# A change to a kernel

A Trainium2 kernel in Tile. Each change is traced through the code before it is run; then its result is given, and at the end why.

## The inputs

From the reference program:

~~~python
D_MODEL = 1024
BATCH = 1
SEQ = 1024
DEPTH = 1
DEC_BATCH = 1
DEC_SEQ = 32
PAST_LEN = 128
CHUNK = 64
MIX_WIDTH = D_MODEL
SB_WIDTH = MIX_WIDTH // 2
SB_HEADS = 8
SB_HEAD_DIM = SB_WIDTH // SB_HEADS
SB_BLOCK = 128
SB_SCALE = SB_HEAD_DIM ** -0.5
GLA_WIDTH = MIX_WIDTH - SB_WIDTH
GLA_HEADS = 4
GLA_KEY_WIDTH = GLA_WIDTH // 2
GLA_HEAD_K = GLA_KEY_WIDTH // GLA_HEADS
GLA_HEAD_V = GLA_WIDTH // GLA_HEADS
GLA_SCALE = GLA_HEAD_K ** -0.5
GATE_RANK = 16
GATE_TAU = 16.0
D_FF = ((8 * D_MODEL // 3 + 127) // 128) * 128
IN_WIDTH = 3 * SB_WIDTH + 2 * GLA_KEY_WIDTH + 2 * GLA_WIDTH + GATE_RANK
EPS = 1e-6
kernel_name = 'hymba_stickbreak_gla_macaron_stream_step'
_drawn_inputs = setup_inputs
def setup_inputs(seed: int = 0) -> dict:
    key = jax.random.key(seed)
    ks = jax.random.split(key, 32)
    def nrm(k, shape, scale):
        return jax.random.normal(k, shape, jnp.float32) * scale
    def gain(k, n):
        return 1.0 + nrm(k, (DEPTH, n), 0.05)
    return {
        'x_prompt': nrm(ks[0], (BATCH, SEQ, D_MODEL), 1.0),
        'x_sample': nrm(ks[1], (DEC_BATCH, DEC_SEQ, D_MODEL), 1.0),
        'cache_sb_k': nrm(ks[2], (DEPTH, DEC_BATCH, PAST_LEN, SB_HEADS, SB_HEAD_DIM), 1.0),
        'cache_sb_v': nrm(ks[3], (DEPTH, DEC_BATCH, PAST_LEN, SB_HEADS, SB_HEAD_DIM), 1.0),
        'state_gla': nrm(ks[4], (DEPTH, DEC_BATCH, GLA_HEADS, GLA_HEAD_K, GLA_HEAD_V), 0.5),
        'g_ffn1': gain(ks[5], D_MODEL),
        'w_ffn1_gate': nrm(ks[6], (DEPTH, D_MODEL, D_FF), D_MODEL ** -0.5),
        'w_ffn1_up': nrm(ks[7], (DEPTH, D_MODEL, D_FF), D_MODEL ** -0.5),
        'w_ffn1_down': nrm(ks[8], (DEPTH, D_FF, D_MODEL), D_FF ** -0.5),
        'g_mix': gain(ks[9], D_MODEL),
        'w_in': nrm(ks[10], (DEPTH, D_MODEL, IN_WIDTH), D_MODEL ** -0.5),
        'w_gate_up': nrm(ks[11], (DEPTH, GATE_RANK, GLA_KEY_WIDTH), GATE_RANK ** -0.5),
        'b_gate': nrm(ks[12], (DEPTH, GLA_KEY_WIDTH), 0.1),
        'g_q': gain(ks[13], SB_HEAD_DIM),
        'g_k': gain(ks[14], SB_HEAD_DIM),
        'g_sb_out': gain(ks[15], SB_HEAD_DIM),
        'g_gla_out': gain(ks[16], GLA_HEAD_V),
        'w_out': nrm(ks[17], (DEPTH, MIX_WIDTH, D_MODEL), MIX_WIDTH ** -0.5),
        'g_ffn2': gain(ks[18], D_MODEL),
        'w_ffn2_gate': nrm(ks[19], (DEPTH, D_MODEL, D_FF), D_MODEL ** -0.5),
        'w_ffn2_up': nrm(ks[20], (DEPTH, D_MODEL, D_FF), D_MODEL ** -0.5),
        'w_ffn2_down': nrm(ks[21], (DEPTH, D_FF, D_MODEL), D_FF ** -0.5),
        'g_final': gain(ks[22], D_MODEL),
    }
def setup_inputs(seed=0):
    import zlib
    import numpy as np
    out = dict(_drawn_inputs(seed))
    spreads = {}
    factors = {'g_q': 4.388, 'g_gla_out': 3.283, 'g_ffn2': 3.679}
    for name, (base, spread) in spreads.items():
        noise = np.random.default_rng([zlib.crc32(name.encode()), seed]).standard_normal(out[name].shape)
        drawn = base * np.exp(spread * noise) if base else spread * noise
        out[name] = __import__('jax').numpy.asarray(drawn.astype(out[name].dtype))
    for name, factor in factors.items():
        out[name] = (out[name] * factor).astype(out[name].dtype)
    return out
~~~

## The kernel

This version passes the check below. Parts that the changes do not touch are left out, as marked.

~~~python
from contextlib import ExitStack
import numpy as np
import concourse.bass as bass
import concourse.tile as tile
from concourse import mybir
F32 = mybir.dt.float32
F32R = mybir.dt.float32r
AF = mybir.ActivationFunctionType
ALU = mybir.AluOpType
PSUM = bass.MemoryType.PSUM
P = 128
D = 1024
KT = 8
FT = 22
SEQ = 1024
DEC = 32
PAST = 128
NB = SEQ // P
NR = SEQ + DEC
CW = 352
# ... lines 21 to 28 left out
        self.S, self.now, self.at = S, 0, {}
# ... lines 30 to 59 left out
        self.S, self.jobs, self.bufs = S, jobs, bufs
# ... lines 61 to 71 left out
def split_to(S, hi, lo, src, pool=False):
# ... lines 73 to 84 left out
    nc.vector.scalar_tensor_tensor(t, v, S.eps, t, op0=ALU.add, op1=ALU.mult)
    nc.vector.scalar_tensor_tensor(y, t, -3.0, y, op0=ALU.add, op1=ALU.mult)
def norm_stat(S, cols, last=False):
# ... lines 88 to 90 left out
    st = S.ps.tile([P, CW], F32, name="st", tag="acc")[:, :n]
# ... lines 92 to 100 left out
    nc.tensor.matmul(st, S.ones_d, acc, start=True, stop=not last)
    if last:
        nc.tensor.matmul(st, S.ones_d, sq, start=False, stop=True)
    y, t = new("rs_y", "rsy", 1), new("rs_t", "rst", 1)
    nc.scalar.activation(y, st, AF.Abs_reciprocal_sqrt, bias=S.eps)
# ... lines 106 to 110 left out
    nc.vector.scalar_tensor_tensor(t, st, S.eps, t, op0=ALU.add, op1=ALU.mult)
# ... lines 112 to 121 left out
SW = 264
HALF = 2 * SW
# ... lines 124 to 137 left out
class Halves:
    def __init__(self, S, g, pe):
        self.S, self.g, self.pe = S, g, pe
        self.acc, self.st, self.y = {}, {}, {}
    def square(self, j, d):
        S, nc = self.S, self.S.nc
        x = S.x[d][:, ss(j)]
        if d == 0:
            if j in self.pe:
                self.st[j] = S.ps.tile([P, 2, 512], F32, name="st", tag="acc")[:, 0, :SW]
# ... lines 148 to 157 left out
    def rms(self, j):
        S, nc = self.S, self.S.nc
        if j in self.pe:
            st = self.st[j]
        else:
            st = S.ps.tile([P, 2, 512], F32, name="st", tag="acc")[:, 0, :SW]
# ... lines 164 to 168 left out
        nc.scalar.activation(y, st, AF.Abs_reciprocal_sqrt, bias=S.eps)
# ... lines 170 to 172 left out
        S, nc = self.S, self.S.nc
# ... lines 174 to 180 left out
        S, nc = self.S, self.S.nc
# ... lines 182 to 198 left out
class Rows:
    BLOCKS = [(0, P, 0, 0), (P, P, 0, 1), (2 * P, P, 1, 0), (3 * P, P, 1, 1), (4 * P, P, 1, 2), (5 * P, P, 2, 0), (6 * P, P, 2, 1)]
# ... lines 201 to 203 left out
        self.S, self.src = S, src
        self.at = [pool.tile([P, D], F32, name=f"rows{n}") for n in range(len(self.BLOCKS))]
# ... lines 206 to 208 left out
    def load(self, *blocks):
        for n in blocks:
            r0, rows, _, _ = self.BLOCKS[n]
            self.S.nc.sync.dma_start(self.at[n][:rows], self.src[r0 : r0 + rows])
    def total(self, n, vector=False):
        nc = self.S.nc
        _, rows, g, c = self.BLOCKS[n]
# ... lines 216 to 221 left out
        S, nc, n = self.S, self.S.nc, 3 if g < 2 else 2
# ... lines 223 to 232 left out
    def turn(self, j, bank):
        S = self.S
        for b, n in enumerate(self.QUARTERS[j]):
            _, _, g, c = self.BLOCKS[n]
            rows = P if b < 2 else SW - 2 * P + 8 * j
# ... lines 238 to 241 left out
        self.S = S
        self.src = [wg[0], wu[0], wg[1], wu[1]]
        self.raw, self.w, self.ps = {}, {}, {}
    def load(self, i):
        S = self.S
# ... lines 247 to 250 left out
        S, nc = self.S, self.S.nc
# ... lines 252 to 262 left out
        S = self.S
# ... lines 264 to 274 left out
        S, nc = self.S, self.S.nc
# ... lines 276 to 285 left out
        S = self.S
# ... lines 287 to 289 left out
        S, nc = self.S, self.S.nc
# ... lines 291 to 305 left out
class Step:
    def __init__(self, S, w, i, gate):
        self.S, self.src, self.i, self.gate = S, (w[2 * i], w[2 * i + 1]), i, gate
# ... lines 309 to 312 left out
        S = self.S
# ... lines 314 to 322 left out
        S, nc = self.S, self.S.nc
# ... lines 324 to 348 left out
    def product(self, p):
        S, nc = self.S, self.S.nc
        wn, bn, role = PRODUCTS[p]
        fresh = role not in self.acc
# ... lines 353 to 363 left out
    def after(self, p):
        S, nc = self.S, self.S.nc
        A = {r: t[:, :, :SW] for r, t in self.acc.items()}
        two = lambda t: t.rearrange("p (s n) -> p s n", s=2)
# ... lines 368 to 388 left out
    def out(self, q, u, ps):
        S, nc = self.S, self.S.nc
        two = lambda t: t.rearrange("p (s n) -> p s n", s=2)
# ... lines 392 to 429 left out
        S = self.S
        S.n_kept = getattr(S, "n_kept", 0) + 1
# ... lines 432 to 451 left out
def first_pair(S, H, R, done, op, steps):
# ... lines 453 to 456 left out
    ahead = Ahead()
# ... lines 458 to 552 left out
def gate_up(S, H, op, steps, among, between, tail, xd, chores, R=None):
# ... lines 554 to 556 left out
    E = mybir.EngineType
# ... lines 558 to 564 left out
    for j in range(4) if R is None else ():
        for n, i in enumerate((0, 1, 2, 3) if j < 3 else (0, 2, 1, 3)):
# ... lines 567 to 590 left out
    for t in range(N):
        for n, p in enumerate(ORDER if t else FIRST):
# ... lines 593 to 609 left out
            if t == N - 1:
                tail(p, xd)
# ... lines 612 to 614 left out
PLAIN = (0, 1, 18, 19, 20, 21)
SPLIT = (18, 19)
class DownStep:
    def __init__(self, D, g, m):
        self.D, self.S, self.g, self.m = D, D.S, g, m
        self.odd = m % 2
    def first(self, raw, k):
        S, nc = self.S, self.S.nc
# ... lines 623 to 635 left out
        S, nc = self.S, self.S.nc
# ... lines 637 to 645 left out
    def emit(self, between):
        S, nc = self.S, self.S.nc
# ... lines 648 to 651 left out
        for n, p in enumerate(ORDER):
            wn, bn, role = PRODUCTS[p]
            fresh = role not in acc
            if fresh:
                acc[role] = S.ps.tile([P, 2, 512], F32, name="pd_" + role, tag="acc")
            t, w = acc[role], self.W[wn]
            for s in range(2):
                for k in range(2):
                    b = self.D.part(self.g, n, k)
                    for i, (u, v) in enumerate(((0, 0), (0, 1), (1, 0))):
                        nc.tensor.matmul(
                            t[:, s, :SW], w[:, u, k * P : k * P + P], b[:, v, ss(s)],
                            start=fresh and k == 0 and i == 0, stop=k == 1 and i == 2, skip_group_check=not fresh,
                        )
            ps = t[:, :, :SW]
            if p == 1:
                c1 = new("s1")
                nc.scalar.activation(c1, ps, AF.Copy, scale=0.5)
# ... lines 670 to 681 left out
class Down:
    def __init__(self, S, wd, done=None):
        self.S, self.src, self.done = S, wd, done
# ... lines 685 to 691 left out
        self.tiles = S.h[:4] + S.XX[:2]
# ... lines 693 to 697 left out
    def load_part(self, g, n):
        for k, i in enumerate(PAIRS[g]):
            self.S.nc.sync.dma_start(self.part(g, n, k).bitcast(F32), self.S.parts[i - 1, n])
# ... lines 701 to 727 left out
    def strassen(self, xd):
        S = self.S
        last = len(PAIRS) - 1
        todo = [(lambda n=n: self.plain_tile(n)) for n in range(12)]
        at = {}
        for n, fn in enumerate(todo):
            at[12 + n // 4, n % 4 * 2] = fn
        for j, key in enumerate(((13, 1), (15, 0), (15, 1), (15, 2), (15, 3))):
            at[key] = lambda j=j: self.plain_slab(j)
        E = mybir.EngineType
        with S.tc.manual_schedule(engines={E.PE, E.DVE, E.Activation, E.Pool, E.SP}):
            for i, st in enumerate(self.steps):
                def between(n):
# ... lines 741 to 752 left out
                    if st.g < last and n % 2 == 0 and 4 * (n // 2) + st.m < 7:
                        self.load_part(st.g + 1, 4 * (n // 2) + st.m)
# ... lines 755 to 757 left out
                st.emit(between)
# ... lines 759 to 763 left out
        S = self.S
# ... lines 765 to 771 left out
    def plain_slab(self, j):
        S = self.S
# ... lines 774 to 781 left out
        self.ws.append(w)
    def plain(self, after, cols):
        S, nc = self.S, self.S.nc
        n = len(PLAIN)
        for c, r in enumerate(cols):
            for d in range(KT):
                pd = S.ps.tile([P, CW], F32, name="pd", tag="acc")[:, : r.stop - r.start]
# ... lines 789 to 796 left out
def run(items, filler=()):
    total, cost = sum(w for w, _ in items), sum(c for c, _ in filler)
    filler = list(filler)
    done = spent = n = 0
    for w, fn in items:
# ... lines 802 to 809 left out
def proj(S, src, cb, load=load_halves):
    nc = S.nc
    hold = {}
    def one(c, k):
        def go():
            if "w" not in hold:
                hold["w"] = load(S, src, S.wp, "w")
            if k == 0:
                hold[c] = S.ps.tile([P, CW], F32, name="pj", tag="acc")
            mm3(nc, hold[c], hold["w"], slice(k * P, k * P + P), S.h[k], cs(c), k == 0, k == KT - 1)
            if k == KT - 1:
                cb(c, hold.pop(c))
        return 3, go
# ... lines 823 to 825 left out
def rsqrt_now(S, st, groups):
# ... lines 827 to 830 left out
    nc.vector.tensor_copy(v[:, : n - groups], st[:, : n - groups])
    nc.vector.tensor_copy(v[:DEC, n - groups :], st[:DEC, n - groups : n])
# ... lines 833 to 839 left out
def rsqrt(S, st, groups):
# ... lines 841 to 844 left out
    nc.vector.tensor_scalar_add(v[:, : n - groups], st[:, : n - groups], EPS)
    nc.vector.tensor_scalar_add(v[:DEC, n - groups :], st[:DEC, n - groups : n], EPS)
# ... lines 847 to 849 left out
def means(S, sq, ones, groups, put, root=None):
    nc = S.nc
    hold = {}
    def some(b0):
        def go():
            if b0 == 0:
                hold["sq"] = sq()
                hold["st"] = S.pst.tile([P, CW], F32, name="st", tag="st")
            for b in range(b0, b0 + 3):
                n = P if b < NB else DEC
                out = hold["st"][:n, groups * b : groups * b + groups]
                nc.tensor.matmul(out, hold["sq"][:, b * P : b * P + n], ones[:, :: P // groups], start=True, stop=True)
            if b0 == 6:
                put((root or rsqrt)(S, hold["st"], groups))
        return 2, go
    return [some(b0) for b0 in (0, 3, 6)]
def spread_in(items, at, step, more):
    for n, x in enumerate(more):
        items.insert(at + n * (step + 1), x)
class Norm:
    def __init__(self, S, t, ones, groups, g):
        self.S, self.t, self.ones, self.groups, self.g = S, t, ones, groups, g
    def stat(self, now=False):
        S = self.S
# ... lines 874 to 877 left out
        def put(r):
            self.r = r
            if self.groups > 1:
                f = P // self.groups
                wide = lambda t, r: (t.rearrange("p b (g f) -> p b g f", f=f), r.unsqueeze(3).broadcast_to([*r.shape, f]))
                spread = lambda t, r: S.nc.gpsimd.tensor_copy(*wide(t, r))
                if now:
                    spread = lambda t, r: S.nc.scalar.activation(*wide(t, r), AF.Copy, scale=-0.5)
                big = S.nbuf[1] if S.nbuf else S.big.tile([P, SEQ], F32, name="nR", tag="b")
                self.r = big[:, :SEQ].rearrange("p (b f) -> p b f", f=P)
                self.last = S.tmp.tile([DEC, 1, P], F32, name="nL", tag="nL", bufs=1)
                spread(self.r, r[:, :NB])
                spread(self.last, r[:DEC, NB:])
        return means(S, square, self.ones, self.groups, put, rsqrt_now if now else None)
    def apply(self):
        return [(2, lambda b0=b0, nb=nb: self.some(b0, nb)) for b0, nb in ((0, 4), (4, 4), (NB, 1))]
    def some(self, b0, nb):
        S, nc, t = self.S, self.S.nc, self.t
        ps = S.ptr.tile([P, 4, P], F32, name="tr", tag="tr")
        rows = P if b0 < NB else DEC
        for b in range(nb):
            if self.groups == 1:
                r = self.r[:rows, b0 + b].broadcast_to([rows, P])
            else:
                r = self.r[:, b0 + b] if b0 < NB else self.last[:, 0]
            nc.tensor.transpose(ps[:, b, :rows], r, S.ident[:rows, :rows])
        w = nb * P if b0 < NB else DEC
        tb = t[:, b0 * P : b0 * P + w]
        nc.vector.scalar_tensor_tensor(tb, tb, self.g, ps.rearrange("p b t -> p (b t)")[:, :w], op0=ALU.mult, op1=ALU.mult)
def square_buf(S):
    return S.nbuf[0] if S.nbuf else S.big.tile([P, NR], F32, name="sqb", tag="f", bufs=2)
def rows_of(S, src, put):
    nc = S.nc
    def four(b0):
        def go():
            ps = S.ptr.tile([P, 4, P], F32, name="tr", tag="tr")
            for b in range(4):
                nc.tensor.transpose(ps[:, b], src()[:, (b0 + b) * P : (b0 + b + 1) * P], S.ident)
            put(b0, P, ps)
        return 3, go
    def last():
        ps = S.ptr.tile([P, 4, P], F32, name="tr", tag="tr")
        nc.tensor.transpose(ps[:DEC, 0], src()[:, SEQ:NR], S.ident)
        put(NB, DEC, ps[:DEC, 0:1])
    return [four(0), four(4), (1, last)]
HS = [slice(0, 64), slice(64, 128)]
def gla_lowrank(S, A, G):
# ... lines 925 to 930 left out
    def one(c):
        def go():
            ps = S.ps.tile([P, CW], F32, name="plr", tag="acc")
            for k in range(KT):
                for a in range(2):
                    nc.tensor.matmul(ps[:32], w[:, k], S.h[k][:, a, cs(c)], start=(k == 0 and a == 0), stop=(k == KT - 1 and a == 1))
            nc.scalar.activation(G.lr[:, cs(c)], ps[:32], AF.Copy)
        return 16, go
    return [one(c) for c in range(NCH)]
def gla_qk(S, A, hp):
    nc = S.nc
    qg, kg = S.x[4 + 2 * hp], S.x[5 + 2 * hp]
    win, load = (A["win2"], load_halves) if hp else (A["win"], load_split)
    q = proj(S, win[12 + hp], lambda c, ps: nc.scalar.activation(qg[:, cs(c)], ps, AF.Copy, scale=0.125), load)
    k = proj(S, win[14 + hp], lambda c, ps: nc.vector.tensor_copy(kg[:, cs(c)], ps), load)
    return q, k
def gla_v(S, A, hp, vs):
    nc = S.nc
    def put(h):
        def cb(c, ps):
            if c == 0:
                vs.append(S.stage.tile([P, NR], F32, name="vs", tag="kf" if h == 0 else "vf"))
            nc.scalar.activation(vs[h][:, cs(c)], ps, AF.Copy)
        return cb
    return [proj(S, A["win2"][16 + 2 * hp + h], put(h)) for h in range(2)]
def gla_items(S, A, G, hp, vs):
    nc = S.nc
    qg, kg = S.x[4 + 2 * hp], S.x[5 + 2 * hp]
    E = lambda name: G.e.tile([P, NR], F32, name=name, tag="E")
    items = []
    T = Ctx()
    T.X = {}
    def logits(c):
        def go():
            if c == 0:
                T.B = G.one.tile([P, NR], F32, name="B", tag="B")
                T.a = E("absl")
            ps = S.pst.tile([P, CW], F32, name="plg", tag="st")
            nc.tensor.matmul(ps, G.wgu[:, hp * P : hp * P + P], G.lr[:, cs(c)], start=True, stop=True)
            nc.scalar.activation(T.a[:, cs(c)], ps, AF.Abs, bias=G.bg[:, hp : hp + 1])
            nc.vector.tensor_scalar(T.B[:, cs(c)], ps, G.bg[:, hp : hp + 1], 0.0, op0=ALU.add, op1=ALU.min)
            if c == NCH - 1:
                nc.scalar.activation(T.a, T.a, AF.Exp, scale=-1.0)
                nc.scalar.activation(T.a, T.a, AF.Ln, bias=1.0)
                nc.vector.tensor_sub(T.B, T.B, T.a)
                nc.vector.tensor_tensor_scan(T.B, G.reset, T.B, 0.0, op0=ALU.mult, op1=ALU.add)
                T.M = {6: level_operand(6), 5: level_operand(5)}
        return go
    def clear():
        T.AT = [G.one.tile([P, NB + 1, P], F32, name=f"AT{h}", tag=f"AT{h}") for h in range(2)]
        for h in range(2):
            nc.gpsimd.memset(T.AT[h], 0.0)
    blk = lambda t, n, half: t[:, :n].rearrange("p (b two h) -> p b two h", two=2, h=half)
    def level_operand(lv):
        half = 1 << lv
        n = SEQ if lv >= 5 else NR
        M = E("M")
        b4, m4, q4, k4 = (blk(t, n, half) for t in (T.B, M, qg, kg))
        ref = b4[:, :, 0, half - 1 : half].broadcast_to([P, n // (2 * half), half])
        nc.vector.tensor_sub(m4[:, :, 1], b4[:, :, 1], ref)
        nc.vector.tensor_sub(m4[:, :, 0], ref, b4[:, :, 0])
        nc.scalar.activation(M[:, :n], M[:, :n], AF.Exp, scale=1.0 / 16)
        nc.vector.tensor_mul(m4[:, :, 0], m4[:, :, 0], k4[:, :, 0])
        nc.vector.tensor_mul(m4[:, :, 1], m4[:, :, 1], q4[:, :, 1])
        return M
    def ahead(lv):
        if lv >= 0:
# ... lines 998 to 1033 stand in the diff
        mask = G.masks[:rows, mask, :w]
        if lv is not None:
# ... lines 1036 to 1053 stand in the diff
                elif lv == 3:
                    products(1)
                else:
                    products(0)
                    carry()
        return go
    def products(lv):
        pr = E("pr")
        n = NR
        if lv is None:
            nc.vector.tensor_mul(pr, qg, kg)
        elif lv == 1:
            m4 = blk(T.M[1], NR, 2)
            for i in range(2):
                o = pr[:, i * NR // 2 : (i + 1) * NR // 2].rearrange("p (b t) -> p b t", t=2)
                nc.vector.tensor_mul(o, m4[:, :, 1], m4[:, :, 0, i : i + 1].broadcast_to([P, NR // 4, 2]))
        else:
            n = NR // 2
            b4, q4, k4 = (blk(t, NR, 1) for t in (T.B, qg, kg))
            o = pr[:, :n].unsqueeze(2)
            nc.vector.tensor_sub(o, b4[:, :, 1], b4[:, :, 0])
            nc.scalar.activation(pr[:, :n], pr[:, :n], AF.Exp, scale=1.0 / 16)
            nc.vector.tensor_mul(o, o, q4[:, :, 1])
            nc.vector.tensor_mul(o, o, k4[:, :, 0])
        T.X[lv] = []
        for h in range(2):
            x = G.e.tile([P, NR], F32R, name="X", tag="E")
            split_to(S, x[HS[h], :n], x[HS[1 - h], :n], pr[HS[h], :n])
            T.X[lv].append(x)
    def sums(lv, h, c0, n, b0, nb, mask):
        def go():
            ps = S.pz.tile([P, 512], F32, name="sm", tag="z")
            nc.tensor.matmul(ps[:, :n], G.ones, T.X[lv][h][:, c0 : c0 + n], start=True, stop=True)
            rows = P if b0 < NB else DEC
            src = ps[:rows, :n].rearrange("p (b t) -> p b t", b=nb)
            if lv is not None:
                src = src.rearrange("p b (g t) -> p b g t", t=1 << lv)
            put(h, b0, nb, lv, mask, src)
        return n / 384, go
    def last_levels(lv):
        if lv is None:
            cols = [(0, 512, 0, 4, 6), (512, 512, 4, 4, 6), (SEQ, DEC, NB, 1, 6)]
        else:
            cols = [(i * 528 + c, n, b0, nb, i + lv) for i in range(1 + lv) for c, n, b0, nb in ((0, 512, 0, 8), (512, 16, NB, 1))]
        return [sums(lv, h, *c) for h in range(2) for c in cols]
    def carry():
        qe, kb = E("qe"), E("kb")
        T.qe, T.kb = qe, kb
        for n0, n1, w in ((0, SEQ, P), (SEQ, NR, DEC)):
            bv = T.B[:, n0:n1].rearrange("p (b t) -> p b t", t=w)
            nc.vector.tensor_sub(kb[:, n0:n1].rearrange("p (b t) -> p b t", t=w), bv[:, :, w - 1 : w].broadcast_to([P, (n1 - n0) // w, w]), bv)
        nc.scalar.activation(kb, kb, AF.Exp, scale=1.0 / 16)
        nc.vector.tensor_mul(kb, kb, kg)
        nc.scalar.activation(qe, T.B, AF.Exp, scale=1.0 / 16)
        nc.vector.tensor_mul(qe, qe, qg)
        T.dec = G.one.tile([P, NB + 1], F32, name="dec", tag="dec")
        nc.scalar.activation(T.dec[:, :NB].unsqueeze(2), T.B[:, :SEQ].rearrange("p (b t) -> p b t", t=P)[:, :, P - 1 : P], AF.Exp, scale=1.0 / 16)
        nc.scalar.activation(T.dec[:, NB : NB + 1], T.B[:, NR - 1 : NR], AF.Exp, scale=1.0 / 16)
        T.kr = G.one.tile([P, NB + 1, P], F32, name="kr", tag="kr")
        T.st = [None] * (NB + 1)
        T.s0 = G.st.tile([P, P], F32, name="s0", tag="S")
        nc.sync.dma_start(T.s0, A["state"][hp])
    T.vr = None
    def put_v(h):
        def put(b0, rows, ps):
            if T.vr is None:
                T.vr = G.one.tile([P, NB + 1, 2, P], F32, name="vr", tag="vr")
            nc.scalar.activation(T.vr[:rows, b0 : b0 + ps.shape[1], h], ps, AF.Copy)
        return put
    def state(b):
        def go():
            rows = P if b < NB else DEC
            ps = S.pav.tile([P, 2, P], F32, name="ps_s", tag="av")
            nc.tensor.matmul(ps, T.kr[:rows, b], T.vr[:rows, b], start=True, stop=True)
            new = G.st.tile([P, P], F32, name="Sn", tag="S")
            for h in range(2):
                if b == 0:
                    nc.vector.tensor_copy(new[HS[h]], ps[HS[h], h])
                else:
                    old = T.st[b - 1] if b < NB else T.s0
                    nc.vector.scalar_tensor_tensor(new[HS[h]], old[HS[h]], T.dec[HS[h], b : b + 1], ps[HS[h], h], op0=ALU.mult, op1=ALU.add)
            T.st[b] = new
# ... lines 1136 to 1157 stand in the diff
    early = hp == 1
    if early:
        items += vt[0] + vt[1]
# ... lines 1161 to 1175 stand in the diff
    T = Ctx()
    q = T.q = S.x[p]
    T.k = T.v = None
    def put_k(c, ps):
        if c == 0:
            T.k = S.stage.tile([P, NR], F32, name="kf", tag="kf")
            T.nk = Norm(S, T.k, S.ones64, 2, S.vec[:, 1:2])
        nc.scalar.activation(T.k[:, cs(c)], ps, AF.Copy)
    def put_v(c, ps):
        if c == 0:
            T.v = S.stage.tile([P, NR], F32, name="vf", tag="vf")
        t = S.tmp.tile([P, 1 + CW], F32, name="vt", tag="vt")
        if c == 0:
            nc.gpsimd.memset(t[:, 0:1], 0.0)
        else:
            nc.gpsimd.tensor_copy(t[:, 0:1], T.part[:, CW:])
        nc.scalar.activation(t[:, 1:], ps, AF.Copy)
        nc.sync.dma_start(A["v"][p][:, cs(c)], t[:, 1:])
        n = CW if c < NCH - 1 else SEQ - c * CW
        nc.gpsimd.tensor_sub(T.v[:, c * CW : c * CW + n], t[:, 1 : n + 1], t[:, :n])
        if n < CW:
            nc.gpsimd.tensor_sub(T.v[:, SEQ : SEQ + 1], t[:, n + 1 : n + 2], S.cvl[:, p : p + 1])
            nc.gpsimd.tensor_sub(T.v[:, SEQ + 1 :], t[:, n + 2 :], t[:, n + 1 : CW])
        T.part = t
    def put_q(c, ps):
        if c == 0:
            T.sq = square_buf(S)
        nc.scalar.activation(T.sq[:, cs(c)], ps, AF.Square)
        nc.vector.tensor_scalar(q[:, cs(c)], ps, S.vec[:, 0:1], 0.125, op0=ALU.mult, op1=ALU.mult)
    def scales(r):
        T.rq = r
        T.rn = S.tmp.tile([P, NB + 1, 2], F32, name="rn", tag="rn")
        nc.gpsimd.tensor_scalar_mul(T.rn, T.rq, -1.0)
    pq = proj(S, A["win2"][p], put_q)
    pk = proj(S, A["win2"][4 + p], put_k)
    pv = proj(S, A["win2"][8 + p], put_v)
    for n in norms[:1]:
        spread_in(pq[0], 0, 7, n.stat())
        pq[2][8:8] = [(4, lambda n=n: [x[1]() for x in n.apply()])]
# ... lines 1215 to 1220 left out
        T.sk = T.nk.stat()
# ... lines 1222 to 1227 left out
    fill.append((0, done))
    return T, fill
def sb_operands(S, A, T, p):
    nc = S.nc
    q, k, v = T.q, T.k, T.v
    T.qh, T.ql, T.ks = ([S.att.tile([P, NR], F32R, name=n, tag=n) for _ in range(2)] for n in ("qh", "ql", "ks"))
    if p > 0:
        split_to(S, T.qh[1], T.ql[1], q)
        for t in (T.qh, T.ql):
            for h in range(2):
                nc.sync.dma_start(t[0][HS[h]].bitcast(F32), t[1][HS[0]].bitcast(F32))
            nc.sync.dma_start(t[1][HS[0]].bitcast(F32), t[1][HS[1]].bitcast(F32))
        a, b = T.ks
        nc.scalar.activation(a, k, AF.Copy)
        nc.sync.dma_start(b[HS[0]].bitcast(F32), a[HS[1]].bitcast(F32))
        nc.vector.tensor_sub(b[HS[1]], k[HS[1]], a[HS[1]].bitcast(F32))
        nc.vector.tensor_sub(a[HS[1]], k[HS[0]], a[HS[0]].bitcast(F32))
    else:
        for h in range(2):
            a, b = HS[h], HS[1 - h]
# ... lines 1248 to 1252 left out
    T.vs = None
    def put(dst, src):
        d4 = dst.rearrange("p b (f d) -> p b f d", d=64)
        split_to(S, d4[:, :, 0::3], d4[:, :, 1:3], src.rearrange("p b (h d) -> p b h d", d=64))
    def put_rows(b0, rows, ps):
        if T.vs is None:
            T.vs = S.att.tile([P, NB + 1, 2 * P], F32R, name="vs", tag="vs", bufs=1)
        put(T.vs[:rows, b0 : b0 + ps.shape[1]], ps)
    T.kc = S.att.tile([P, 2, PAST], F32R, name="kc", tag="kc", bufs=1)
    T.vc = S.att.tile([P, 1, 2 * P], F32R, name="vc", tag="vc", bufs=1)
    ck = S.tmp.tile([P, PAST], F32, name="ck", tag="ck", bufs=1)
    nc.sync.dma_start(ck, A["ck"][p])
    for h in range(2):
        split_to(S, T.kc[HS[h], h], T.kc[HS[1 - h], h], ck[HS[h]])
# ... lines 1267 to 1270 left out
    put(T.vc, cv[:, 1:])
    return rows_of(S, lambda: v, put_rows)
def av_sum(S, out, av, h):
    nc = S.nc
    a, b = slice(64 * h, 64 * h + 64), slice(64 - 64 * h, 128 - 64 * h)
    n = av.shape[-1]
    t = S.tmp.tile([P, 256], F32, name="avt", tag="avt")
    nc.scalar.activation(t[a, :n], av[b], AF.Copy)
    nc.vector.tensor_add(out, t[a, :n], av[a])
class Block:
    def __init__(self, S, T, p, h, i):
        self.S, self.T, self.p, self.h, self.i = S, T, p, h, i
    def scores(self):
        S, T, h, i = self.S, self.T, self.h, self.i
# ... lines 1285 to 1287 left out
        f = S.big.tile([P, NR], F32, name="f", tag="f", bufs=2)
        w = S.big.tile([P, SEQ], F32, name="w", tag="b")
# ... lines 1290 to 1301 left out
        S, T, i = self.S, self.T, self.i
# ... lines 1303 to 1306 left out
        ps = S.ptr.tile([P, 4, P], F32, name="tr", tag="tr")
# ... lines 1308 to 1312 left out
    def values(self):
        S, T, h, j = self.S, self.T, self.h, self.i // 2
        wt = T.wt.pop((h, j))
        av = S.pav.tile([P, 256], F32, name="av", tag="av")
        nk = 2 * j + 2
        for kb in range(nk):
            o = P if kb == nk - 1 else 0
            for a in range(2):
                S.nc.tensor.matmul(av[:, o:], T.vs[:, kb, h * P : h * P + P], wt[kb // 4][:, kb % 4, a, o:], start=kb == 0 and a == 0, stop=kb == nk - 1 and a == 1)
        av_sum(S, S.x[self.p][HS[h], j * 256 : j * 256 + 256], av, h)
class Sample:
    W = PAST + DEC
    def __init__(self, S, T, p):
        self.S, self.T, self.p = S, T, p
    def scores(self):
        S, T, W = self.S, self.T, self.W
        nc = S.nc
        z = S.pz.tile([P, 512], F32, name="zs", tag="z")
        f = S.tmp.tile([DEC, 2, W], F32, name="fs", tag="fs", bufs=1)
        w = self.w = S.tmp.tile([DEC, 2, W], F32, name="ws", tag="ws", bufs=1)
        zv = z[:DEC, : 2 * W].rearrange("p (h s) -> p h s", h=2)
        for h in range(2):
            qh, ql, kn = T.qh[h][:, SEQ:NR], T.ql[h][:, SEQ:NR], T.ks[h][:, SEQ:NR]
# ... lines 1336 to 1339 left out
        for h in range(2):
            nc.scalar.activation(f[:, h], zv[:, h], AF.Sigmoid, scale=T.rn[:DEC, NB, h : h + 1])
            nc.scalar.activation(w[:, h], zv[:, h], AF.Sigmoid, scale=T.rq[:DEC, NB, h : h + 1])
            nc.vector.tensor_mul(w[:, h, PAST:], w[:, h, PAST:], S.mask[:DEC, :DEC])
            wr = w[:, h][:, ::-1]
            nc.vector.tensor_tensor_scan(wr, f[:, h][:, ::-1], wr, 0.0, op0=ALU.mult, op1=ALU.add)
    def turn(self):
        S, w = self.S, self.w
        nc = S.nc
        ps = S.ptr.tile([P, 4, P], F32, name="tr", tag="tr")
        for h in range(2):
            nc.tensor.transpose(ps[:, 0, h * DEC : h * DEC + DEC], w[:, h, :PAST], S.ident[:DEC, :DEC])
            nc.tensor.transpose(ps[:DEC, 1, h * DEC : h * DEC + DEC], w[:, h, PAST:], S.ident[:DEC, :DEC])
        self.wc = S.tmp.tile([P, 2, 2 * DEC], F32R, name="wc", tag="wc", bufs=1)
        self.wn = S.tmp.tile([DEC, 2, 2 * DEC], F32R, name="wn", tag="wn", bufs=1)
        split_to(S, self.wc[:, 0], self.wc[:, 1], ps[:, 0, : 2 * DEC])
        split_to(S, self.wn[:, 0], self.wn[:, 1], ps[:DEC, 1, : 2 * DEC])
    def values(self):
        S, T = self.S, self.T
        nc = S.nc
        av = S.pav.tile([P, 256], F32, name="avs", tag="av")
        for h in range(2):
            o = av[:, h * DEC : h * DEC + DEC]
            hc, hw = slice(h * P, h * P + P), slice(h * DEC, h * DEC + DEC)
            for a in range(2):
                nc.tensor.matmul(o, T.vc[:, 0, hc], self.wc[:, a, hw], start=a == 0, stop=False)
            for a in range(2):
                nc.tensor.matmul(o, T.vs[:DEC, NB, hc], self.wn[:, a, hw], start=False, stop=a == 1)
            av_sum(S, S.x[self.p][HS[h], SEQ:NR], o, h)
def sb_items(S, A, T, p, vt):
    T.wt = {}
    blocks = [Block(S, T, p, h, i) for h in range(2) for i in range(NB)]
    sm = Sample(S, T, p)
    items = [(1, blocks[0].scores)] + vt[:1] + [(1, blocks[1].scores)] + vt[1:] + [(1, blocks[2].scores)]
    late = None
    for n, b in enumerate(blocks):
        w = (b.i + 2) / 3
        for k0 in range(0, b.i + 1, 4):
            items.append((w, lambda b=b, k0=k0: b.turn(k0)))
        if late is not None:
            items.append((w, late))
# ... lines 1381 to 1383 left out
        if n + 3 < len(blocks):
            items.append((w, blocks[n + 3].scores))
        if n == 2:
            items.append((1, sm.scores))
        if n == 4:
            items.append((1, sm.turn))
        if n == 6:
            items.append((1, sm.values))
    items.append((1, late))
    return items
def out_group(S, parts, d, c):
    nc = S.nc
    ps = S.ps.tile([P, CW], F32, name="po", tag="acc")
    n = 4 * len(parts)
    for m in range(n):
        slabs, k0 = parts[m // 4]
# ... lines 1400 to 1403 left out
def body(tc, A):
    nc = tc.nc
    S = Ctx()
    S.nc = nc
    S.tc = tc
# ... lines 1409 to 1411 left out
    with ExitStack() as top:
        pool = opener(top)
        const = pool("const")
        S.eps = const.tile([P, 1], F32, name="eps")
# ... lines 1416 to 1418 left out
        S.ones_d = const.tile([P, P], F32, name="ones_d")
# ... lines 1420 to 1422 left out
        S.ident, S.ones64, S.mask = (consts[:, n] for n in range(3))
        S.ones128 = const.tile([P, P], F32, name="ones128")
        nc.vector.memset(S.ones128, 1.0 / P)
        S.vec = const.tile([P, 4], F32, name="vec")
        S.cvl = const.tile([P, 4], F32, name="cvl")
        S.mhalf = const.tile([P, 2 * NB + 2], F32, name="mhalf")
        nc.gpsimd.memset(S.mhalf, -0.5)
        xp = pool("xp")
        xall = xp.tile([P, KT, NR], F32, name="x")
        S.x = [xall[:, d] for d in range(KT)]
# ... lines 1433 to 1436 left out
        hp = pool("hp")
        S.h = [hp.tile([P, 2, NR], F32R, name=f"h{d}") for d in range(KT)]
        S.wp = pool("wp", 2)
        S.hidden, S.hid2, S.parts = A["hid"], A["hid2"], A["parts"]
        def ffn_pools(es, part, inner, between=None, late=False):
            S.ps = opener(inner)("psf", 4, space=PSUM)
            def parts_pool():
                parts = opener(part)("parts", side="right")
                S.XX = [parts.tile([P, 2, NR], F32R, name=f"part{k}") for k in range(6)]
# ... lines 1446 to 1465 left out
        def parts(H, *names):
            return [lambda n=n, k=k: H.part(n, k, 0 if n == "T3" else 2) for n in names for k in range(4)]
        mix = lambda *ls: [fn for fns in zip(*ls) for fn in fns]
        with ExitStack() as es:
# ... lines 1470 to 1472 left out
            S.rows = opener(inner)("rows")
            wide = es.enter_context(ExitStack())
            H = Halves(S, gains[:, 0], ())
# ... lines 1476 to 1496 left out
            def done():
                wide.close()
                S.parts_pool()
                downs.append(Down(S, A["w1d"]))
# ... lines 1501 to 1512 left out
            G = Ctx()
# ... lines 1514 to 1519 left out
        with ExitStack() as es:
# ... lines 1521 to 1525 left out
            S.ptr = pool("pst", 2, space=PSUM)
            S.pav = pool("psv", 1, space=PSUM)
            S.pst = pool("psn", 1, space=PSUM)
            with ExitStack() as eg:
                pool = opener(eg)
                G.e, G.small, G.one, G.st = pool("ge", 5), pool("gs"), pool("g1"), pool("gst", NB + 2)
                S.big = pool("gbig", 2)
                S.nbuf = None
                G.reset = G.small.tile([P, NR], F32, name="reset")
# ... lines 1535 to 1542 left out
                nc.scalar.activation(G.ones, S.ones128, AF.Copy, scale=float(P))
# ... lines 1544 to 1553 left out
                def gate(h):
                    def cb(c, ps):
                        t = S.tmp.tile([P, CW], F32, name="rs", tag="sq")
                        o = S.x[4 + h][:, cs(c)]
                        if h < 2:
                            o = S.tmp.tile([P, CW], F32, name="oc", tag="oc", bufs=1)
# ... lines 1560 to 1574 left out
            with ExitStack() as eg:
# ... lines 1576 to 1589 left out
                for p in range(4):
# ... lines 1591 to 1593 left out
                    else:
# ... lines 1595 to 1606 left out
                        st, tn = prev.stat(), prev.apply()
                        rd = [(1, lambda n=n: ready(n // 3, n % 3)) for n in range(9)]
                        among = [st[:1], st[1:2], st[2:] + [(0, lambda: back(4))]] + [[r] for r in rd[:3]]
                        among += [tn[:1], tn[1:2], tn[2:] + [(0, lambda: back(5))], rd[3:4], rd[4:6]] + [[r] for r in rd[6:]]
                        fill = [x for n, g in enumerate(groups[:-5]) for x in [g] + (among[n] if n < len(among) else [])]
                    items = sb_items(S, A, T, p, vt)
                    run(items, fill)
# ... lines 1614 to 1617 left out
                st, g = prev.stat(True), last_groups
                for item in (g[0], st[0], g[1], st[1], st[2], g[2], g[3], g[4]):
                    item[1]()
                for item, n in zip(prev.apply(), (slice(0, 512), slice(512, SEQ), slice(SEQ, NR))):
# ... lines 1622 to 1624 left out
        with ExitStack() as es:
            H = Halves(S, gains[:, 2], ())
# ... lines 1627 to 1643 left out
            def outs():
                with ExitStack() as eo:
                    slb = opener(eo)("slb", 4)
                    slabs_b = [load_split(S, A["wo"][4 + j], slb, "slb") for j in range(4)]
                    two = [S.ps.tile([P, 2, 512], F32, name="po", tag="acc") for d in range(4)]
# ... lines 1649 to 1724 left out
def layouts(i):
    c = np.ascontiguousarray
    rows = lambda p, s: np.concatenate([p.reshape(SEQ, -1), s.reshape(DEC, -1)], 0)
    tiles = lambda w: c(w.reshape(KT, P, -1, P).transpose(2, 1, 0, 3)).reshape(-1, P, KT * P)
    def down(w):
        tile = lambda f, d: w[f * P : f * P + P, d * P : d * P + P]
        out = []
        for g in PAIRS:
            blocks = []
# ... lines 1734 to 1737 left out
        blocks = [w[f * P : f * P + P, m * 256 : m * 256 + 256] for m in range(4) for f in PLAIN]
# ... lines 1739 to 1756 left out
    two = lambda v: np.concatenate([v[0], v[0]])
# ... lines 1758 to 1765 left out
def kernel(**inputs):
# ... lines 1767 to 1777 left out
    A["parts"] = nc.dram_tensor("part_spill", (FT // 2 - 3, 7, P, 2, HALF), F32, kind="Internal").ap()
# ... lines 1779 to 1798 left out
~~~

## The check

Each version is built for the chip and then run in the instruction-level simulator with its race detector on. The run must end, and the outputs must be finite and agree with the reference within bounds. A version can fail by a data race, a semaphore race, a deadlock, NaN or inf, wrong values, a read of memory that it has not written, or a refusal by the build. The simulator fills memory that was never written with NaN and refuses most reads of bytes that still belong to an earlier tile. Tile gives a tile its slot at its first write; tiles of one tag take their slots in the order in which the code first writes them, while other ready work may be reordered; a deadlock over slots is found when the kernel is built.

## Change 1, to the kernel above

~~~diff
--- before.py
+++ after.py
@@ -998,36 +998,26 @@
             T.M[lv] = level_operand(lv)
     def pair(name):
         return [S.pz.tile([P, 512], F32, name=name, tag="z") for _ in range(2)]
-    def level6(b0):
-        def go():
-            if b0 == 0:
-                T.ps = pair("g6")
-            M, ps = T.M[6], T.ps
-            for b in range(b0, b0 + 4):
-                o = b * P
-                for h in range(2):
-                    nc.tensor.matmul(ps[h][:64, b * 64 : b * 64 + 64], M[HS[h], o : o + 64], M[HS[h], o + 64 : o + P], start=True, stop=True)
-            if b0:
-                for h in range(2):
-                    nc.scalar.activation(T.AT[h][0:64, 0:NB, 64:P], ps[h][:64].rearrange("p (b t) -> p b t", b=NB), AF.Copy)
-                ahead(4)
-        return go
-    def level5(b0):
-        def go():
-            if b0 == 0:
-                T.ps = pair("g5")
-            M, ps = T.M[5], T.ps
-            for b in range(b0, b0 + 4):
-                o = b * 64
-                for h in range(2):
-                    nc.tensor.matmul(ps[h][:32, b * 32 : b * 32 + 32], M[HS[h], o : o + 32], M[HS[h], o + 32 : o + 64], start=True, stop=True)
-            if b0 == 12:
-                for h in range(2):
-                    p4 = ps[h][:32].rearrange("p (b two t) -> p b two t", two=2, t=32)
-                    nc.scalar.activation(T.AT[h][0:32, 0:NB, 32:64], p4[:, :, 0], AF.Copy)
-                    nc.scalar.activation(T.AT[h][64:96, 0:NB, 96:P], p4[:, :, 1], AF.Copy)
-                ahead(3)
-        return go
+    def level6():
+        M, ps = T.M[6], pair("g6")
+        for b in range(NB):
+            o = b * P
+            for h in range(2):
+                nc.tensor.matmul(ps[h][:64, b * 64 : b * 64 + 64], M[HS[h], o : o + 64], M[HS[h], o + 64 : o + P], start=True, stop=True)
+        for h in range(2):
+            nc.scalar.activation(T.AT[h][0:64, 0:NB, 64:P], ps[h][:64].rearrange("p (b t) -> p b t", b=NB), AF.Copy)
+        ahead(4)
+    def level5():
+        M, ps = T.M[5], pair("g5")
+        for b in range(2 * NB):
+            o = b * 64
+            for h in range(2):
+                nc.tensor.matmul(ps[h][:32, b * 32 : b * 32 + 32], M[HS[h], o : o + 32], M[HS[h], o + 32 : o + 64], start=True, stop=True)
+        for h in range(2):
+            p4 = ps[h][:32].rearrange("p (b two t) -> p b two t", two=2, t=32)
+            nc.scalar.activation(T.AT[h][0:32, 0:NB, 32:64], p4[:, :, 0], AF.Copy)
+            nc.scalar.activation(T.AT[h][64:96, 0:NB, 96:P], p4[:, :, 1], AF.Copy)
+        ahead(3)
     def put(h, b0, n, lv, mask, src):
         out = T.AT[h][:, b0 : b0 + n] if b0 < NB else T.AT[h][:DEC, NB : NB + 1, :DEC]
         rows, _, w = out.shape
@@ -1036,18 +1026,27 @@
             out = out.rearrange("p b (g two t) -> p b g two t", two=2, t=1 << lv)[:, :, :, 1]
             mask = mask.rearrange("p (g two t) -> p g two t", two=2, t=1 << lv)[:, :, 1]
         nc.vector.copy_predicated(out, mask.unsqueeze(1).broadcast_to(list(out.shape)), src)
-    def gram(lv, b0, n):
+    def tail(name):
+        ps = S.pst.tile([P, CW], F32, name=name, tag="st")
+        return [ps[:, h * DEC : h * DEC + DEC] for h in range(2)]
+    def gram(lv, b0):
         def go():
             pss = pair("gr")
-            w = P if b0 < NB else DEC
-            for b in range(b0, b0 + n):
+            outs = [[pss[h][:, b * P : b * P + P] for h in range(2)] for b in range(4)]
+            if b0:
+                outs.append(tail("grl"))
+            for b, out in enumerate(outs):
+                w = P if b0 + b < NB else DEC
                 for h in range(2):
-                    m = T.M[lv][HS[h], b * P : b * P + w]
-                    nc.tensor.matmul(pss[h][:w, (b - b0) * P : (b - b0) * P + w], m, m, start=True, stop=True)
+                    m = T.M[lv][HS[h], (b0 + b) * P : (b0 + b) * P + w]
+                    nc.tensor.matmul(out[h][:w, :w], m, m, start=True, stop=True)
             for h in range(2):
-                ps = pss[h].rearrange("p (b t) -> p b t", t=P)
-                put(h, b0, n, lv, 1 + lv, ps[:w, :n, :w].rearrange("p b (g two t) -> p b g two t", two=2, t=1 << lv)[:, :, :, 1])
-            if b0 == 8:
+                for b, n, ps in ((b0, 4, pss[h]), (NB, 1, outs[-1][h])):
+                    if b < NB or b0:
+                        w = P if b < NB else DEC
+                        ps = ps.rearrange("p (b t) -> p b t", b=n)
+                        put(h, b, n, lv, 1 + lv, ps[:w, :, :w].rearrange("p b (g two t) -> p b g two t", two=2, t=1 << lv)[:, :, :, 1])
+            if b0:
                 if lv == 4:
                     ahead(2)
                     ahead(1)
@@ -1136,22 +1135,28 @@
             if b >= NB - 1:
                 nc.sync.dma_start(A["sp" if b < NB else "ss"][hp], new)
         return go
-    def outp(b0, n):
+    def outp(b0):
         def go():
             pss = pair("go")
-            for b in range(b0, b0 + n):
+            blocks = [(b0 + b, [pss[h][:, b * P : b * P + P] for h in range(2)]) for b in range(4)]
+            if b0:
+                blocks.append((NB, tail("gol")))
+            for b, outs in blocks:
                 rows = P if b < NB else DEC
-                outs = [pss[h][:, (b - b0) * P : (b - b0) * P + rows] for h in range(2)]
                 for h in range(2):
-                    nc.tensor.matmul(outs[h], T.vr[:rows, b, h], T.AT[h][:rows, b, :rows], start=True, stop=b == 0)
+                    fresh = b == b0 or b == NB and h == 0
+                    nc.tensor.matmul(outs[h], T.vr[:rows, b, h], T.AT[h][:rows, b, :rows], start=fresh, stop=b == 0, skip_group_check=True)
+            for b, outs in blocks:
+                rows = P if b < NB else DEC
                 s = None if b == 0 else T.st[b - 1] if b < NB else T.s0
                 for h in range(2 if b else 0):
-                    nc.tensor.matmul(outs[h], s[HS[h]], T.qe[HS[h], b * P : b * P + rows], start=False, stop=True)
-            w = n * P if b0 < NB else DEC
+                    nc.tensor.matmul(outs[h], s[HS[h]], T.qe[HS[h], b * P : b * P + rows], start=False, stop=True, skip_group_check=True)
             for h in range(2):
-                nc.scalar.activation(S.x[4 + 2 * hp + h][:, b0 * P : b0 * P + w], pss[h][:, :w], AF.Copy)
+                o = S.x[4 + 2 * hp + h]
+                nc.scalar.activation(o[:, b0 * P : b0 * P + 512], pss[h], AF.Copy)
+                if b0:
+                    nc.scalar.activation(o[:, SEQ:NR], blocks[-1][1][h], AF.Copy)
         return go
-    parts = ((0, 4), (4, 4), (8, 1))
     diag = last_levels(None)
     items += [(0, lambda: products(None))] + [(1, logits(c)) for c in range(NCH)] + [(0, clear)]
     vt = [rows_of(S, lambda h=h: vs[h], put_v(h)) for h in range(2)]
@@ -1161,15 +1166,15 @@
     items += diag
     if not early:
         items.append((24, lambda: None))
-    items += [(3, level6(b0)) for b0 in (0, 4)] + [(3, level5(b0)) for b0 in (0, 4, 8, 12)]
+    items += [(6, level6), (12, level5)]
     for lv in range(4, 1, -1):
-        items += [(2 * n, gram(lv, b0, n)) for b0, n in parts]
+        items += [(8 + b0 // 4, gram(lv, b0)) for b0 in (0, 4)]
     items += last_levels(1) + last_levels(0)
     if not early:
         items += vt[0] + vt[1]
     items += rows_of(S, lambda: T.kb, lambda b0, rows, ps: nc.vector.tensor_copy(T.kr[:rows, b0 : b0 + ps.shape[1]], ps))
     items += [(2, state(b)) for b in range(NB + 1)]
-    items += [(4 * n, outp(b0, n)) for b0, n in parts]
+    items += [(16 + b0 // 2, outp(b0)) for b0 in (0, 4)]
     return items
 def sb_project(S, A, p, norms=()):
     nc = S.nc
~~~

### Trace

1. The hunks, in order.
- Hunk 1: `level6` and `level5` become single items. Same matmuls, same `pair` tiles of tag "z", same copies into `T.AT`.
- Hunk 2: new `tail(name)` takes one `S.pst` tile [P, CW] of tag "st" and returns columns 0:32 for h=0 and 32:64 for h=1. `gram` handles block NB inside the b0=4 item, through `tail("grl")`.
- Hunk 3: `outp` handles block NB through `tail("gol")`, splits the matmuls into two loops, changes `start` to `fresh`, and adds a copy to `o[:, SEQ:NR]`.
- Hunk 4: the loops over `parts` are replaced and the item weights change, which moves the fillers in `run`.

2. Hunk 1. Level 6: b=0 writes columns 0:64, b=7 writes 448:512 of `ps[h][:64]`. Level 5: b=15 writes 480:512. Each matmul is a closed group with start and stop, and start clears bits only, not data. The instruction sequence equals the old one with no filler between the pieces. The z tiles are held for a shorter span of code, so slot pressure does not rise.

3. Hunk 2, indices. `outs` has 4 entries for b0=0 and 5 for b0=4. For b0=4, b=0 gives block 4, columns 512:640 of `T.M[lv]`. b=4 gives block 8, w=32, columns 1024:1056. For lv=4,3,2 `level_operand` has n=NR, so those columns are written. Sources for `put`: `pss[h]` becomes [128,4,128]; the tail view [128,32] becomes [128,1,32], cut to `ps[:32,:,:32]`, which the matmul `out[h][:w, :w]` wrote. For b0=0 the second tuple has b=NB and `b < NB or b0` is false, so it is skipped. `if b0:` runs `ahead`, `products` and `carry` at the last item of the level, as `b0 == 8` did.

4. Hunk 2, banks. The tail tile is [128, 352] fp32, 1408 bytes per partition, inside one 2 KiB bank. The operands are `m = T.M[lv][HS[h], ...]` with `HS = [slice(0, 64), slice(64, 128)]`. For h=0 both operands start at partition 0 and span 64 rows; for h=1 they start at partition 64. The Trainium skill, "TensorE: Matmul & The Clock Gate", states that the row of the tile position follows the start partition of the operands, and that matmuls in different row groups run concurrently, a few nanoseconds apart. So h=0 and h=1 are different row tiles.

5. Do the two row tiles write one bank? In the old code h=0 wrote `pss[0]` and h=1 wrote `pss[1]`, separate tiles and separate banks, for every block including NB. That is what `pair` provides. In the new code, at b0=4, b=4:
- h=0: `matmul(ps[:32, 0:32], M[0:64, 1024:1056], ...)`
- h=1: `matmul(ps[:32, 32:64], M[64:128, 1024:1056], ...)`

Both write partitions 0:32, quadrant 0, of the same "st" bank, and the inner loop `for h in range(2)` issues them back to back. The Trainium skill, "PSUM — Partial Sum Buffer", states that different row tiles cannot access one bank at the same time, that software must synchronise them, and that two such writes of one tiling mode into one bank and quadrant raise the collision error at 4 or more fp32 columns. Each write has 32 columns. Disjoint columns give no protection, since the guard goes by bank and quadrant.

6. Is anything placed between the two? The columns are disjoint, so no data dependency joins them, and no other instruction is written between them. Tile gives two TensorE instructions on one bank queue order only. Program order of start and completion does not prevent overlap in time. The printed lines hold no wait. This is a PSUM bank conflict, first at `gram(4, 4)` for the first `hp`, and again at lv=3 and lv=2.

7. Hunk 3, written-bits in the pair banks. b0=0, bank `pss[h]`: b=0 has `fresh` true, clears the bits of the whole bank on all four quadrants (output of 128 partitions), and writes 0:128. b=1,2,3 have start false, find clear bits in 128:512 and overwrite. Second loop: b=0 is skipped by `range(2 if b else 0)`; b=1..3 add the state term where the bits are set. b0=4: block 4 is fresh, blocks 5..7 overwrite, and all four then accumulate. One start per bank, disjoint columns: the values equal the old ones.

8. Hunk 3, written-bits in the tail. `fresh = b == b0 or b == NB and h == 0` parses as `b == b0 or (b == NB and h == 0)`. At b=8, h=0 starts, clears the bank and writes 0:32; h=1 overwrites 32:64 on clear bits. Shapes: `T.vr[:32, 8, h]` is [32,128], `T.AT[h][:32, 8, :32]` is [32,32], and the output is [128,32]. Both matmuls use partitions 0:32, the same row tile, so this pair is sound.

9. Hunk 3, second loop at b=8. `s = T.s0`; h=0 uses `s[0:64]` with `T.qe[0:64, 1024:1056]`, and h=1 uses `s[64:128]` with `T.qe[64:128, 1024:1056]`. The outputs are columns 0:32 and 32:64 of one bank on all 128 partitions, issued consecutively. This is the conflict of step 5 a second time, later in the item list.

10. Hunk 3, copies. `o[:, b0*P : b0*P+512]` covers 0:512 and 512:1024, and `o[:, SEQ:NR]` takes `blocks[-1][1][h]`, [128,32]. All 1056 columns are written. `o` aliases qg and kg; their last readers are in `carry`, written earlier. `T.st[b-1]` and `T.s0` stay live in a pool of NB+2 = 10 slots: s0 and nine states.

11. Tag "st" has one slot (`pool("psn", 1, ...)`). Could a tail tile wait on a holder whose readers come later? Each tail tile is written and read inside one item. `logits` does the same with "plg". `means` holds its "st" tile across three items, so a `means` filler spread around `gram(lv, 4)` could form a slot cycle. The filler list for these items is in lines left out, so this stays open. The tag size does not grow, because the tail shape equals that of "plg".

12. Hunk 4. The weight totals are close to the old ones: gram 8+9 against 8+8+2, outp 16+18 against 16+16+4. Only filler positions shift, and the order among the items is kept.

13. Weighing. Indices, shapes and written-bits close in steps 2, 3, 7, 8 and 10. The slot cycle of step 11 is only possible and rests on unseen lines. The same-bank writes from row tiles at partitions 0 and 64 follow from the printed lines on every schedule that issues them in written order, with no wait between them. The forecast is a failure by PSUM bank conflict, first met in the "grl" tile at `gram(4, 4)`.

Verdict before the run: it fails with a data race (chance of passing: 17 in 100).

### Result

The version failed with a data race.

~~~text
PsumBankConflict: PSUM bank conflict (core 0): PE WRITE(grl_8885) and the earlier PE WRITE(grl_8885) both use PSUM bank 7, partitions 0-31, and nothing orders them: the earlier instruction is PE instruction #5942 and engine PE is only synchronized with PE instructions through #5912. PSUM collision: two Tensor Engine matmuls from different row tiles (stationary operands at SBUF partitions 0 and 64, tiling mode 64x32) write the same PSUM bank quadrant (partitions 0-31 and 0-31) without ordering. The PE array runs different row tiles of one tiling mode concurrently; on trn2 this is NRT error 1004 (PSUM_COLLISION) at 4 or more fp32 columns per matmul and silently wrong sums at 1-2 columns.
Prior Instruction I-8894 :  PE Matmult out=[dt.float32@grl_8885_set:[[352, 32], [1, 32]]] in=[dt.float32@M_8753_set+1024:[[1056, 64], [1, 32]], dt.float32@M_8753_set+1024:[[1056, 64], [1, 32]]] start_tensor_calc=True stop_tensor_calc=True tile_size=(64, 32) tile_position=(0, 0) 
Current Instruction I-8895 :  PE Matmult out=[dt.float32@grl_8885_set+32:[[352, 32], [1, 32]]] in=[dt.float32@M_8753_set+68608:[[1056, 64], [1, 32]], dt.float32@M_8753_set+68608:[[1056, 64], [1, 32]]] start_tensor_calc=True stop_tensor_calc=True tile_size=(64, 32) tile_position=(64, 0)  update:S[PE_49]+=3
~~~

## Trying a fix

Steps 5 and 9 found this fault: `grl_8885`, PSUM bank 7, partitions 0-31, takes I-8894 from row tile (0, 0) and I-8895 from (64, 0). A repair must give each head its own bank in both tails; `S.pav` supplies one, and `gol` then needs a start per head.

~~~diff
--- before.py
+++ after.py
@@ -1028,6 +1028,7 @@
         nc.vector.copy_predicated(out, mask.unsqueeze(1).broadcast_to(list(out.shape)), src)
     def tail(name):
-        ps = S.pst.tile([P, CW], F32, name=name, tag="st")
-        return [ps[:, h * DEC : h * DEC + DEC] for h in range(2)]
+        a = S.pst.tile([P, CW], F32, name=name, tag="st")
+        b = S.pav.tile([P, 256], F32, name=name + "v", tag="av")
+        return [a[:, :DEC], b[:, :DEC]]
     def gram(lv, b0):
         def go():
@@ -1145,5 +1146,5 @@
                 rows = P if b < NB else DEC
                 for h in range(2):
-                    fresh = b == b0 or b == NB and h == 0
+                    fresh = b == b0 or b == NB
                     nc.tensor.matmul(outs[h], T.vr[:rows, b, h], T.AT[h][:rows, b, :rows], start=fresh, stop=b == 0, skip_group_check=True)
             for b, outs in blocks:
~~~

Heads 0 and 1 now write banks of tags "st" and "av", as `pair` separates the other blocks, and both `gol` banks start with cleared bits. No tag grows past one bank. The failing version reached the simulator, so its "st" slots already resolved; the new demand is the single "av" slot, which `state` and the printed `values` take and release inside one item. An unseen longer holder of "av", or a later fault so far hidden, is the remaining risk, and a small one. Chance of passing: 86 in 100.

The patched version passed the check.

The run confirms that the patched version builds, ends without a race and gives right values; it was not run on a chip. The patch cures the fault and keeps the change except for the packing of both heads into one tile, but each tail now also takes the single "av" slot that `state` uses. A bank for each head is not the only repair, as "must" had it: a wait between the matmuls of the two row tiles would also remove the conflict. `S.ptr`, with two slots, is another possible source for both heads, not tried. The `fresh` edit was not tested apart from `tail`.

## Why change 1 failed

The rule is in the message and in the Trainium skill, "PSUM — Partial Sum Buffer": different row tiles of one tiling mode run concurrently and may not write one bank and quadrant unordered. In the original kernel `pair` protected these matmuls with one tile per head.

By the same page a chip raises the collision error, status 1004, at 4 or more fp32 columns (not run).

The trace in hindsight. Step 5 decided the case and holds. Step 9's second conflict, on "gol", was not reached by the failing run; in the patched version each head has its own bank there too. Step 11 rested on the left-out filler list: the build of the failing version gave a program, so no slot cycle on tag "st" arose. The message does not name the level or `hp`; `gram(4, 4)` of the first `hp` is likely.

To carry over. When a change packs the outputs of two matmuls into one PSUM tile, compare the start partitions of their operands. If they are different row tiles of one tiling mode writing the same quadrant, give each its own bank or put a wait or an explicit drain between them. If an accumulation is split over two banks, each bank needs its own `start` or, on trn2, a VectorE memset to 0 with no `start` on any matmul there.
